# A change to a kernel

A Trainium2 kernel in Tile for eight cores. Each change is traced through the code before it is run; then its result is given, and at the end why.

## The inputs

From the reference program:

~~~python
D_MODEL = 1024
BATCH = 1
SEQ = 512
DEPTH = 2
CHUNK = 64
Q_BLOCK = 128
N_MIXERS = 2
N_CONV_LAYERS = (DEPTH + 1) // 2
N_ATTN_LAYERS = DEPTH // 2
CONV_WIDTH = 31
N_HEADS = 8
HEAD_DIM = D_MODEL // N_HEADS // 2
V_DIM = 2 * HEAD_DIM
N_GROUPS = 4
EXPERTS_PER_GROUP = 8
N_EXPERTS = N_GROUPS * EXPERTS_PER_GROUP
TOP_K = 2
D_EXPERT = D_MODEL // 2
ROW_BLOCK = 256
EPS = 1e-6
kernel_name = "hybrid_conv_diffattn_hmoe"
_drawn_inputs = setup_float32
def setup_float32(seed: int = 0) -> dict:
    key = jax.random.key(0)
    ks = iter(jax.random.split(key, 32))
    f32 = jnp.float32
    def nrm(shape, scale):
        return jax.random.normal(next(ks), shape, f32) * scale
    def gain(shape):
        return 1.0 + nrm(shape, 0.02)
    D, NC, NA = D_MODEL, N_CONV_LAYERS, N_ATTN_LAYERS
    return {
        "x": nrm((BATCH, SEQ, D), 1.0),
        "norm1_g": gain((DEPTH, D)),
        "norm2_g": gain((DEPTH, D)),
        "conv_w_in": nrm((NC, D, 2 * D), D ** -0.5),
        "conv_b_in": nrm((NC, 2 * D), 0.02),
        "conv_dw": nrm((NC, CONV_WIDTH, D), CONV_WIDTH ** -0.5),
        "conv_dw_b": nrm((NC, D), 0.02),
        "conv_ln_g": gain((NC, D)),
        "conv_ln_b": nrm((NC, D), 0.02),
        "conv_w_out": nrm((NC, D, D), D ** -0.5),
        "conv_b_out": nrm((NC, D), 0.02),
        "attn_w_qkv": nrm((NA, D, 3 * D), D ** -0.5),
        "attn_q_g": gain((NA, HEAD_DIM)),
        "attn_k_g": gain((NA, HEAD_DIM)),
        "attn_lq1": nrm((NA, HEAD_DIM), 0.1),
        "attn_lk1": nrm((NA, HEAD_DIM), 0.1),
        "attn_lq2": nrm((NA, HEAD_DIM), 0.1),
        "attn_lk2": nrm((NA, HEAD_DIM), 0.1),
        "attn_subln_g": gain((NA, V_DIM)),
        "attn_w_o": nrm((NA, D, D), D ** -0.5),
        "moe_w_grp": nrm((DEPTH, D, N_GROUPS), D ** -0.5),
        "moe_b_grp": nrm((DEPTH, N_GROUPS), 0.01),
        "moe_w_exp": nrm((DEPTH, D, N_EXPERTS), D ** -0.5),
        "moe_b_exp": nrm((DEPTH, N_EXPERTS), 0.01),
        "moe_w1": nrm((DEPTH, N_EXPERTS, D, D_EXPERT), D ** -0.5),
        "moe_w3": nrm((DEPTH, N_EXPERTS, D, D_EXPERT), D ** -0.5),
        "moe_w2": nrm((DEPTH, N_EXPERTS, D_EXPERT, D), D_EXPERT ** -0.5),
    }
def setup_float32(seed=0):
    import zlib
    import numpy as np
    out = dict(_drawn_inputs(seed))
    spreads = {}
    factors = {'attn_q_g': 4.045,
     'attn_k_g': 3.078,
     'attn_lq1': 5.234,
     'attn_subln_g': 2.832,
     'moe_b_grp': 8.0,
     'moe_b_exp': 3.95}
    for name, (base, spread) in spreads.items():
        noise = np.random.default_rng([zlib.crc32(name.encode()), seed]).standard_normal(out[name].shape)
        drawn = base * np.exp(spread * noise) if base else spread * noise
        out[name] = __import__('jax').numpy.asarray(drawn.astype(out[name].dtype))
    for name, factor in factors.items():
        out[name] = (out[name] * factor).astype(out[name].dtype)
    return out
def setup_inputs():
    return {k: jnp.asarray(v).astype(jnp.bfloat16) for k, v in setup_float32(0).items()}
~~~

## The kernel

This version passes the check below. Parts that the changes do not touch are left out, as marked.

~~~python
import math
import concourse.bass as bass
import concourse.tile as tile
from concourse import mybir
from concourse.kernels.custom_comms.mesh import (
    tile_mesh_allgather_device,
    tile_mesh_alltoall_device,
)
F32 = mybir.dt.float32
BF = mybir.dt.bfloat16
FH = mybir.dt.float16
I32 = mybir.dt.int32
AF = mybir.ActivationFunctionType
OP = mybir.AluOpType
AX = mybir.AxisListType
E8 = ("core_a", "core_b", "hbm")
GROUPS = [list(range(8))]
EPS = 1e-6
LAM_INIT = 0.8 - 0.6 * math.exp(-0.3)
ENGINES = [getattr(mybir.EngineType, n) for n in ("Pool", "Activation", "PE", "DVE", "SP")]
CW = 31
NDVE = 8
CAP = 64
D = 1024
K8 = 8
def input_shard_spec():
    return {
        "moe_w1": (None, E8, None, None),
        "moe_w3": (None, E8, None, None),
        "moe_w2": (None, E8, None, None),
        "conv_dw": (None, None, E8),
        "conv_dw_b": (None, E8),
    }
SET_EXP = "natural_log_exp_and_others"
SET_SILU = "silu_and_others"
SET_SIG = "sigmoid_and_others"
class Act:
    def __init__(self, tc):
        self.tc, self.nc = tc, tc.nc
        self.since, self.pre = [], None
    def _order(self, a, b):
        self.tc.add_manual_dep(
            a.ins,
            b.ins.name,
            mybir.DependencyInfo(mybir.DependencyClass.NoSync, mybir.DependencyReason.DATA),
            reason="activation table",
        )
    def table(self, name):
        i = self.nc.scalar.preload_act_table_set(name)
        for p in self.since + ([self.pre] if self.pre is not None else []):
            self._order(i, p)
        self.since, self.pre = [], i
    def fence(self):
        self.since, self.pre = [], None
    def _add(self, i):
        if self.pre is not None:
            self._order(i, self.pre)
        self.since.append(i)
        return i
    def activation(self, *a, **k):
        return self._add(self.nc.scalar.activation(*a, **k))
    def copy(self, *a, **k):
        return self._add(self.nc.scalar.copy(*a, **k))
class Kern:
    def __init__(self, tc, ins, outs):
        self.tc, self.nc, self.ins, self.out = tc, tc.nc, ins, outs[0]
        self.act = Act(tc)
        self.wq = []
    def ps(self, shape, dt=F32, name="p"):
        return self.psA.tile(shape, dt, tag="p", name=name)
    def pss(self, shape, dt=F32, name="s"):
        return self.psB.tile(shape, dt, tag="s", bufs=1, name=name)
    def rstd(self, out, ss, n):
        nc = self.nc
        lt = self.tmp.tile(list(out.shape), F32, tag="lnt%d" % out.free_size(), name="lnt")
        self.act.activation(lt[:], ss, AF.Ln, bias=self.eps[: out.shape[0], :], scale=1.0 / n)
        self.act.activation(out, lt[:], AF.Exp, scale=-0.5)
    def warm(self, src, n, after=None):
        for i in range(n):
            m = self.nc.tensor.matmul(self.wps[:, 0 : src.free_size()], self.ones128[:], src, start=True, stop=True)
            if after is not None:
                self.order(m, after)
    def order(self, a, b):
        self.tc.add_manual_dep(
            a.ins,
            b.ins.name,
            mybir.DependencyInfo(mybir.DependencyClass.NoSync, mybir.DependencyReason.DATA),
            reason="order",
        )
    def build(self):
        tc, nc, ins = self.tc, self.nc, self.ins
        from contextlib import ExitStack
        with ExitStack() as st:
            P = lambda name, bufs: st.enter_context(tc.sbuf_pool(name=name, bufs=bufs))
# ... lines 95 to 100 left out
            self.wps = self.psB.tile([128, 512], F32, tag="warm", name="wps")
# ... lines 102 to 106 left out
    def setup(self):
        tc, nc, ins = self.tc, self.nc, self.ins
        c = self.const
        scr = self.wpool.tile([128, 12288], BF, tag="w", name="scr")
# ... lines 111 to 113 left out
        sa = self.big.tile([128, 4096], BF, tag="a8", bufs=1, name="sa")
        sb = self.big.tile([128, 4096], BF, tag="b8", bufs=1, name="sb")
# ... lines 116 to 122 left out
        self.junk = self.big.tile([128, 2, D], BF, tag="xg", name="junk")
# ... lines 124 to 127 left out
        def ident(dt, name):
            t = c.tile([128, 128], dt, name=name)
            nc.gpsimd.memset(t[:], 1.0)
            nc.gpsimd.affine_select(
                out=t[:], in_=t[:], compare_op=OP.is_equal, fill=0.0, base=0, pattern=[[-1, 128]], channel_multiplier=1
            )
            return t
        self.ones128 = c.tile([128, 128], BF, name="ones128")
        nc.vector.memset(self.ones128[:], 1.0 / 128)
        self.zero = c.tile([128, 512], BF, name="zero")
# ... lines 138 to 140 left out
        rows = self.rows = c.tile([128, 128], BF, name="rows")
        rowb = self.rowb = c.tile([128, 128], BF, name="rowb")
# ... lines 143 to 161 left out
        self.w_in = self.big.tile([128, K8, 256], BF, tag="Y", name="w_in")
# ... lines 163 to 166 left out
        self.xo = c.tile([128, 512], BF, name="xo")
# ... lines 168 to 172 left out
        self.w_out = self.big.tile([128, K8, D], BF, tag="wo", name="w_out")
        for k in range(K8):
            self.wload(self.w_out[:, k, :], ins["conv_w_out"][0, k * 128 : k * 128 + 128, :])
        def bc(vec, name):
            t = c.tile([128, 512], BF, name=name)
            for h in range(2):
                nc.gpsimd.dma_start(
                    out=t[h * 64 : h * 64 + 64, :],
                    in_=vec[:, h * 512 : h * 512 + 512].to_broadcast([64, 512]),
                )
            return t
        self.b_out = bc(ins["conv_b_out"][0:1, :], "b_out")
        self.g2 = [bc(ins["norm2_g"][l : l + 1, :], "g2_%d" % l) for l in range(2)]
        self.g1 = bc(ins["norm1_g"][1:2, :], "g1")
        self.wr, self.br = [], []
        for l in range(2):
            w = self.tmp.tile([128, K8, 64], BF, tag=("hTo", "hown")[l], bufs=1, name="wr%d" % l)[:, :, 0:36]
            nc.gpsimd.dma_start(out=w[:, :, 0:4], in_=ins["moe_w_grp"][l].rearrange("(k p) n -> p k n", p=128))
            nc.gpsimd.dma_start(out=w[:, :, 4:36], in_=ins["moe_w_exp"][l].rearrange("(k p) n -> p k n", p=128))
            b = c.tile([128, 36], BF, name="br%d" % l)
            nc.gpsimd.dma_start(out=b[:, 0:4], in_=ins["moe_b_grp"][l : l + 1, :].to_broadcast([128, 4]))
            nc.gpsimd.dma_start(out=b[:, 4:36], in_=ins["moe_b_exp"][l : l + 1, :].to_broadcast([128, 32]))
            self.wr.append(w)
            self.br.append(b)
        lv = c.tile([128, 4, 64], BF, name="lv")
        for i, n in enumerate(["attn_lq1", "attn_lk1", "attn_lq2", "attn_lk2"]):
            nc.gpsimd.dma_start(out=lv[:, i, :], in_=ins[n][0:1, :].to_broadcast([128, 64]))
        self.lv = lv
        self.wqkv = c.tile([128, K8, 384], BF, name="wqkv")
        self.eps = c.tile([128, 1], F32, name="eps")
        nc.vector.memset(self.eps[:], EPS)
        self.mean_w = c.tile([128, 128], BF, name="mean_w")
        nc.vector.memset(self.mean_w[:], 1.0 / 1024)
        self.id_h = ident(FH, "id_h")
        self.ones_f = c.tile([128, 128], F32, name="ones_f")
        nc.vector.memset(self.ones_f[:], 1.0)
        self.msq_w = c.tile([128, 128], BF, name="msq_w")
        nc.vector.memset(self.msq_w[:], 0.25)
        self.pair = c.tile([128, 128], F32, name="pair")
        idf = self.id_f
        nc.vector.tensor_copy(self.pair[:], idf[:])
        nc.vector.tensor_copy(self.pair[0:64, 64:128], idf[0:64, 0:64])
        nc.vector.tensor_copy(self.pair[64:128, 0:64], idf[64:128, 64:128])
        self.E = c.tile([128, 64], BF, name="E")
        for p0 in (0, 64):
            nc.vector.tensor_copy(self.E[p0 : p0 + 64, :], idf[p0 : p0 + 64, p0 : p0 + 64])
        self.U = c.tile([128, 128], BF, name="U")
        self.ones0 = c.tile([128, 128], BF, name="ones0")
        nc.gpsimd.memset(self.U[:], 1.0)
        for h in range(2):
            s = self.U[:, h * 64 : h * 64 + 64]
            nc.gpsimd.affine_select(
                out=s, in_=s, compare_op=OP.is_ge, fill=0.0, base=-1, pattern=[[1, 64]], channel_multiplier=-1
            )
        nc.vector.memset(self.ones0[0:64, :], 1.0)
        nc.vector.memset(self.ones0[64:128, :], 0.0)
        self.blk64 = c.tile([128, 128], BF, name="blk64")
# ... lines 230 to 232 left out
        self.iota1 = c.tile([128, CAP], FH, name="iota1")
        nc.gpsimd.iota(self.iota1[:], [[1, CAP]], base=1, channel_multiplier=0, allow_small_or_imprecise_dtypes=True)
        self.mL = c.tile([128, 128], BF, name="mL")
        self.mR = c.tile([128, 64], BF, name="mR")
        nc.gpsimd.memset(self.mL[:], 0.0)
        for c0 in range(2):
            nc.gpsimd.memset(self.mL[c0 * 64 : c0 * 64 + 1, 0:64], 1.0)
        nc.gpsimd.memset(self.mR[:], -1e30)
    def wload(self, out, in_, after=None):
        i = self.nc.sync.dma_start(out=out, in_=in_)
        if after is not None:
            self.tc.add_manual_dep(
                i.ins,
                after.ins.name,
                mybir.DependencyInfo(mybir.DependencyClass.Sync, mybir.DependencyReason.DATA),
                reason="exchange first",
            )
        elif len(self.wq) >= 4:
            self.tc.add_manual_dep(
                i.ins,
                self.wq[-4].ins.name,
                mybir.DependencyInfo(mybir.DependencyClass.Sync, mybir.DependencyReason.DATA),
                reason="weights in flight",
            )
        self.wq.append(i)
    def load_experts(self, l):
        ins = self.ins
        res = []
        for e in range(4):
            w = self.wpool.tile([128, 12288], BF, tag="w", name="w%d%d" % (l, e))
            w1 = w[:, 0:4096].rearrange("p (k f) -> p k f", k=8)
            w3 = w[:, 4096:8192].rearrange("p (k f) -> p k f", k=8)
            w2 = w[:, 8192:12288].rearrange("p (k f) -> p k f", k=4)
            res.append((w1, w3, w2))
        def chunks():
            for e in range(4):
                for wt, n, step in zip(res[e], ("moe_w1", "moe_w3", "moe_w2"), (2, 2, 1)):
                    src = ins[n][l, e].rearrange("(k p) f -> p k f", p=128)
                    for k in range(0, wt.shape[1], step):
                        after = yield
                        self.wload(wt[:, k : k + step, :], src[:, k : k + step, :], after)
        it = chunks()
        next(it)
        return res, it
    def issue(self, it, n, after=None):
        for _ in range(n):
            try:
                it.send(after)
            except StopIteration:
                return
            after = None
    def conv(self):
        tc, nc, ins = self.tc, self.nc, self.ins
        c, tmp = self.const, self.tmp
        self.act.table(SET_EXP)
        xT = self.xT
        for t in range(4):
            tp = self.ps([128, 8, 128], BF, name="tpx")
            for k in range(K8):
                nc.tensor.transpose(tp[:, k, :], self.x_all[:, t, k * 128 : k * 128 + 128], self.id_bf[:])
            nc.vector.tensor_copy(xT[:, :, t * 128 : t * 128 + 128], tp[:])
        tp = self.pss([128, 128], BF, name="tp")
        lastt = nc.tensor.transpose(tp[:], self.rows[:], self.id_bf[:])
        cols = self.cols = c.tile([128, 128], F32, name="cols")
        nc.vector.tensor_copy(cols[:], tp[:])
        self.c_g1 = cols[:, 0:8]
        self.warm(self.zero[:], 4, lastt)
        tq = self.pss([128, 2, 128], BF, name="tq")
        for hh in range(2):
            for p0 in (0, 64):
                nc.tensor.transpose(tq[p0 : p0 + 64, hh, :], self.rows[:, hh * 64 : hh * 64 + 64], self.id_bf[:])
        NPE = CW - NDVE
        tap2 = c.tile([128, 2, NPE, 2], BF, name="tap2")
        nc.vector.tensor_copy(tap2[:], tq[:, :, 26 + NDVE : 26 + CW].unsqueeze(3).to_broadcast([128, 2, NPE, 2]))
        whi, wlo = self.wg[:, 0], self.wg[:, 1]
        for k in range(K8):
            self.whi_last = self.act.activation(
                whi[:, k, :], self.w_in[:, k, :], AF.Copy, scale=self.c_g1[:, k : k + 1]
            )
            nc.vector.scalar_tensor_tensor(
                wlo[:, k, :], self.w_in[:, k, :], self.c_g1[:, k : k + 1], whi[:, k, :], op0=OP.mult, op1=OP.subtract
            )
        ss = c.tile([128, 4], F32, name="ssx")
        rs = c.tile([128, 4], F32, name="rsx")
# ... lines 317 to 320 left out
        self.rstd(rs[:], ss[:], D)
        pa = self.ps([128, 512], name="pa")
        pg = self.ps([128, 512], name="pg")
        for k in range(K8):
            if k == 4:
                prs = self.ps([128, 512], name="prs")
                rr4 = tmp.tile([128, 4, 128], F32, tag="f512", bufs=4, name="rr4")
                for t in range(4):
                    rr = rr4[:, t, :]
                    nc.vector.tensor_scalar(rr, self.ones_f[:], rs[:, t : t + 1], None, op0=OP.mult)
                    lastp = nc.tensor.matmul(
                        prs[:, t * 128 : t * 128 + 128], rr, self.id_f[:], start=True, stop=True, skip_group_check=True
                    )
            for i, w in enumerate((whi, wlo)):
                st = dict(start=k == 0 and i == 0, stop=k == 7 and i == 1)
                nc.tensor.matmul(pg[:], w[:, k, 128:256], xT[:, k, :], **st)
                lastp = nc.tensor.matmul(pa[:], w[:, k, 0:128], xT[:, k, :], **st)
        self.dg = self.big.tile([128, 2 * NPE, 64], BF, tag="pp", name="dg")
        nc.vector.tensor_tensor(
# ... lines 340 to 343 left out
        )
        tp = self.pss([128, 128], BF, name="tpb")
        nc.tensor.transpose(tp[:], self.rowb[:], self.id_bf[:])
        colb = c.tile([128, 128], F32, name="colb")
        nc.vector.tensor_copy(colb[:], tp[:])
        self.c_lng = colb[:, 8:16]
        self.c_lnb = colb[:, 16:24]
        self.qg = c.tile([128, 1], F32, name="qg")
        nc.vector.tensor_scalar(self.qg[:], colb[:, 58:59], 0.125, None, op0=OP.mult)
        self.kg = colb[:, 59:60]
        self.sg = c.tile([128, 1], F32, name="sg")
        nc.vector.tensor_scalar(self.sg[:], colb[:, 60:61], 1.0 - LAM_INIT, None, op0=OP.mult)
        for l in range(2):
            w = c.tile([128, K8, 36], F32, name="wrg%d" % l)
            nc.gpsimd.tensor_tensor(
                w[:],
                self.wr[l],
# ... lines 361 to 364 left out
        rsb = tmp.tile([128, 512], F32, tag="f512", bufs=4, name="rsb")
# ... lines 366 to 368 left out
        gv = tmp.tile([128, 512], F32, tag="f512", bufs=4, name="gv")
        av = tmp.tile([128, 512], F32, tag="f512", bufs=4, name="av")
        sg = tmp.tile([128, 512], F32, tag="f512", bufs=4, name="sg")
        PAD = CW - 1
# ... lines 373 to 390 left out
        acc = tmp.tile([128, 512], F32, tag="f512", bufs=4, name="acc")
# ... lines 392 to 423 left out
        mean = tmp.tile([128, 64], F32, tag="mean", bufs=1, name="mean")
        nm2 = tmp.tile([128, 64], F32, tag="nm2", bufs=1, name="nm2")
        var = tmp.tile([128, 64], F32, tag="var", bufs=1, name="var")
        rl = tmp.tile([128, 64], F32, tag="rl", bufs=1, name="rl")
# ... lines 428 to 430 left out
        lt = tmp.tile([128, 64], F32, tag="lt64", bufs=1, name="lt64")
# ... lines 432 to 435 left out
        z = tmp.tile([128, 8, 64], F32, tag="f512", bufs=4, name="z")
# ... lines 437 to 440 left out
        s32 = tmp.tile([128, 8, 64], F32, tag="f512", bufs=4, name="s32")
        shi, slo = self.shi, self.slo
        py = self.ps([128, 512], name="py")
# ... lines 444 to 454 left out
        xb = tmp.tile([128, 512], F32, tag="f512", bufs=4, name="xb")
        nc.gpsimd.tensor_tensor(xb[:], self.xo[:], self.b_out[:], op=OP.add)
        self.xr = c.tile([128, 512], F32, name="xr")
# ... lines 458 to 460 left out
    def proj(self, py, parts, w):
        nc = self.nc
        n, first = len(parts), None
        for k in range(8):
            for i, s in enumerate(parts):
                for h in range(2):
# ... lines 467 to 474 left out
                    first = first or m
        return first
    def norm_own(self, g, name):
        nc, tmp = self.nc, self.tmp
        ss = tmp.tile([128, 2], F32, tag="ss1", name="ss1")
        junk = tmp.tile([128, 512], BF, tag="junk5", bufs=1, name="junk5")
        pt = self.pss([128, 1], name="pt")
        for i in range(2):
            cs = slice(i * 256, i * 256 + 256)
            self.act.activation(junk[:, cs], self.xr[:, cs], AF.Square, accum_out=ss[:, i : i + 1])
        for i in range(2):
            nc.tensor.matmul(pt[:], self.pair[:], ss[:, i : i + 1], start=i == 0, stop=i == 1)
        rs = tmp.tile([128, 1], F32, tag="rs1", name="rs1")
        self.rstd(rs[:], pt[:], D)
        h = tmp.tile([128, 512], FH, tag="hown", bufs=1, name=name)
        def half(i):
            cs = slice(i * 256, i * 256 + 256)
            return nc.vector.scalar_tensor_tensor(h[:, cs], self.xr[:, cs], rs[:], g[:, cs], op0=OP.mult, op1=OP.mult)
        return h, rs, half
    def own_T(self, h):
        nc = self.nc
        tp = self.ps([128, 4, 128], FH, name="tph")
        for j in range(4):
            nc.tensor.transpose(tp[:, j, :], h[:, j * 128 : j * 128 + 128], self.id_h[:])
        hT = self.tmp.tile([128, 4, 128], FH, tag="hTo", bufs=1, name="hTo")
        nc.vector.tensor_copy(hT[:], tp[:])
        return hT
    def logits(self, l):
        nc, tmp = self.nc, self.tmp
        pl = self.ps([128, 36], name="pl")
        hd = tmp.tile([128, 8, 64], F32, tag="hd", bufs=1, name="hd")
        for j2 in range(2):
            tp = self.ps([128, 2, 128], F32, name="tph")
            for j in range(2):
                c0 = (j2 * 2 + j) * 128
                nc.tensor.transpose(tp[:, j, :], self.xr[:, c0 : c0 + 128], self.id_f[:])
            for d in range(2):
                ot, it = hd[:, d * 4 + j2 * 2 : d * 4 + j2 * 2 + 2, :], tp[:, :, d * 64 : d * 64 + 64]
                nc.vector.tensor_copy(ot, it)
        ks = (0, 1, 4, 5, 2, 3, 6, 7)
        for k in ks:
            for d in range(2):
                nc.tensor.matmul(
# ... lines 518 to 521 left out
                    stop=k == ks[-1],
                    skip_group_check=True,
                )
        return pl
    def route(self, l, pl, rs):
        nc, tmp = self.nc, self.tmp
        T = lambda n, w=1: tmp.tile([128, w], F32, tag=n, name=n, bufs=1)
        lg = T("lg", 36)
        nc.vector.scalar_tensor_tensor(lg[:], pl[:], rs[:], self.br[l][:], op0=OP.mult, op1=OP.add)
        ngm = T("ngm")
        nc.vector.reduce_max(ngm[:], lg[:, 0:4], axis=AX.X, negate=True)
        pen = T("pen", 4)
        nc.vector.tensor_scalar(pen[:], lg[:, 0:4], ngm[:], 0.0, op0=OP.add, op1=OP.is_lt)
# ... lines 535 to 556 left out
        )
        gates = T("gates", 32)
        rden = T("rden")
        nc.vector.reciprocal(rden[:], sm[:])
        self.last_gate = nc.vector.tensor_scalar(gates[:], exm[:], rden[:], rgs[:], op0=OP.mult, op1=OP.mult)
        return gates
    def onehot(self, pos2, n, name):
        nc = self.nc
        P = self.big.tile([128, n, CAP], FH, tag="pp", name="P" + name)
        step = n // 2
        for i in range(0, n, step):
            self.last_eq = nc.vector.tensor_tensor(
                P[:, i : i + step, :].rearrange("p n (a b) -> p n a b", b=2),
                pos2[:, i : i + step, :].unsqueeze(2).to_broadcast([128, step, CAP // 2, 2]),
                self.iota1[:].rearrange("p (a b) -> p a b", b=2).unsqueeze(1).to_broadcast([128, step, CAP // 2, 2]),
                op=OP.is_equal,
            )
        return P
    def moe(self, l):
        tc, nc, ins = self.tc, self.nc, self.ins
        c, tmp = self.const, self.tmp
# ... lines 578 to 580 left out
        else:
            W = self.W1
        pl = self.logits(l)
        h, rs, half = self.norm_own(self.g2[l], "h2")
        hall = self.big.tile([128, 8, 512], FH, tag="a8", bufs=1, name="hall")
        def send(i):
            cs = slice(i * 256, i * 256 + 256)
            tile_mesh_allgather_device(
                tc, hall[:, :, cs], h[:, cs], "R p f -> S p R f", replica_groups=GROUPS, stream="hall%d" % i
            )
        half(0)
# ... lines 592 to 594 left out
        gr = tmp.tile([128, 8, 4], F32, tag="gr", bufs=1, name="gr")
# ... lines 596 to 599 left out
        m = tmp.tile([128, 8, 4], BF, tag="m", bufs=1, name="m")
        got = nc.vector.tensor_scalar(m[:], gr[:], 0.0, None, op0=OP.is_gt)
        if l == 0:
            self.issue(it, 99, got)
        pp = self.pss([128, 8, 4], name="pp")
        nc.tensor.matmul(pp[:], self.U[:], m[:], start=True, stop=False, skip_group_check=True)
        for s in range(1, 8):
            nc.tensor.matmul(
                pp[:, s:8, :], self.ones0[:], m[:, 0 : 8 - s, :], start=False, stop=s == 7, skip_group_check=True
            )
        posm = tmp.tile([128, 32], F32, tag="posm", bufs=1, name="posm")
        pos2 = tmp.tile([128, 32, 2], FH, tag="pos2", bufs=1, name="pos2")
        flat = lambda t: t[:].rearrange("p r e -> p (r e)")
        b2 = lambda t: flat(t).unsqueeze(2).to_broadcast([128, 32, 2])
        nc.vector.scalar_tensor_tensor(pos2[:], b2(pp), 1.0, b2(m), op0=OP.add, op1=OP.mult)
        nc.vector.scalar_tensor_tensor(posm[:], flat(pp), 1.0, flat(m), op0=OP.add, op1=OP.mult)
        P = self.onehot(pos2, 32, "m")
        gate = self.last_eq
        grh = tmp.tile([64, 8, 4], FH, tag="grh", bufs=1, name="grh")
        nc.vector.tensor_copy(grh[:], gr[0:64, :, :])
        pn = self.pss([128, 4], name="pn")
        for r in range(8):
            nc.tensor.matmul(pn[:], self.ones0[:], m[:, r, :], start=r == 0, stop=r == 7)
        cf = tmp.tile([1, 12], F32, tag="cf", bufs=1, name="cf")
        ci = tmp.tile([1, 5], I32, tag="ci", bufs=1, name="ci")
        cmpj = tmp.tile([1, 4, 7], F32, tag="cmpj", bufs=1, name="cmpj")
# ... lines 626 to 635 left out
        nc.vector.tensor_scalar(cf[:, 4:5], cf[:, 7:8], cf[:, 6:7], 5.0, op0=OP.max, op1=OP.min)
        nc.vector.tensor_copy(ci[:], cf[:, 0:5])
        P4 = P[:].rearrange("p (r e) c -> p r (e c)", e=4)
        xg = self.big.tile([128, 8, 4, CAP], FH, tag="xg", name="xg")
        self.gather(hall, P4, 4, xg)
        if l == 0:
            wq = ins["attn_w_qkv"][0].rearrange("(k p) n -> p k n", p=128)
            for a in range(3):
                self.wload(
                    self.wqkv[:, :, a * 128 : a * 128 + 128],
                    wq[:, :, bass.ds(self.pid * 128 + a * 1024, 128)],
                    after=gate if a == 0 else None,
                )
            self.w_o = self.big.tile([128, K8, D], BF, tag="wo", name="w_o")
            for k in range(K8):
                self.wload(self.w_o[:, k, :], ins["attn_w_o"][0, k * 128 : k * 128 + 128, :])
        GT = self.big.tile([128, 2, 8, 64], FH, tag="GT", name="GT")
        gps = self.pss([128, 2, 4], name="gps")
        gsl = tmp.tile([128, 2], F32, tag="gsl", bufs=1, name="gsl")
        Y = self.big.tile([128, 2, D], BF, tag="Y", name="Y")
        for ep in range(2):
            hid = []
            for e in (2 * ep, 2 * ep + 1):
                hid.append(self.ffn_in(W[e], lambda k, e=e: xg[:, k, e, :]))
                if e == 2:
                    case = nc.values_load(ci[0:1, 4:5], min_val=0, max_val=5)
                    tc.switch_hint({en: case for en in ENGINES}, 6, label="rounds%d" % l)
            pair = lambda r: P4[0:64, r, ep * 128 : ep * 128 + 128]
            tp = self.ps([128, 8, 64], FH, name="tpg")
            for r in range(8):
                nc.tensor.transpose(tp[:, r, :], pair(r), self.id_h[0:64, 0:64])
                nc.tensor.matmul(
                    gps[:, ep, :], pair(r), grh[:, r, :], start=r == 0, stop=r == 7, skip_group_check=True
                )
            nc.vector.tensor_copy(GT[:, ep, :, :], tp[:])
            for i in range(2):
                sl = slice(i * 64, i * 64 + 64)
                nc.vector.tensor_copy(gsl[sl, ep : ep + 1], gps[sl, ep, 2 * ep + i : 2 * ep + i + 1])
            yp = [self.ps([128, 512], name="yp%d" % h2) for h2 in range(2)]
            for f in range(4):
                for h2 in range(2):
                    for i in range(2):
                        nc.tensor.matmul(
                            yp[h2][i * 64 : i * 64 + 64, :],
                            hid[i][:, f, :],
                            W[2 * ep + i][2][:, f, h2 * 512 : h2 * 512 + 512],
                            start=f == 0,
                            stop=f == 3,
                            skip_group_check=True,
                        )
            g1 = gsl[:, ep : ep + 1]
            nc.vector.tensor_scalar(Y[:, ep, 0:512], yp[0][:], g1, None, op0=OP.mult)
            self.act.activation(Y[:, ep, 512:1024], yp[1][:], AF.Copy, scale=g1)
        part = self.big.tile([128, 8, 512], BF, tag="b8", bufs=1, name="part")
        self.act.fence()
        for arm in tc.Switch(case, 6, hint="rounds%d" % l):
            extra = None
            if 1 <= arm <= 4:
                extra = self.extra_round(W, arm - 1, posm, grh, hall)
            self.combine(GT, Y, extra, part)
            if arm == 5:
                for e in range(4):
                    nv = nc.values_load(ci[0:1, e : e + 1], min_val=0, max_val=7)
                    with tc.For_i(0, nv, 1) as _:
                        self.combine(None, None, self.extra_round(W, e, posm, grh, hall), part)
        self.act.fence()
        if l == 0:
            one = tmp.tile([1, 1], F32, tag="one", bufs=1, name="one")
            self.act.copy(one[:], part[0:1, 0, 0:1])
            self.act.table(SET_EXP)
        recv = self.big.tile([128, 8, 512], BF, tag="a8", bufs=1, name="recv")
        nh = 2
        w = 512 // nh
        for c0 in range(nh):
            cs = slice(c0 * w, c0 * w + w)
            tile_mesh_alltoall_device(
                tc, recv[:, :, cs], part[:, :, cs], replica_groups=GROUPS, stream="sum%d" % c0
            )
        for c0 in range(nh):
            cs = slice(c0 * w, c0 * w + w)
            pr = self.ps([128, w], name="pr")
            for r in range(8):
                nc.tensor.matmul(pr[:], self.id_bf[:], recv[:, r, cs], start=r == 0, stop=r == 7)
            if l == 0:
                i = nc.vector.tensor_tensor(self.xr[:, cs], self.xr[:, cs], pr[:], op=OP.add)
                if c0 == 1:
                    self.W1, self.it1 = self.load_experts(1)
                    self.issue(self.it1, 3, i)
                    self.warm(recv[:, 7, :], 2)
            else:
                self.finish(c0, w, pr)
    def gather(self, hall, P, ne, xg):
        nc = self.nc
        n = ne * CAP
        for j in range(4):
            pgs = [self.ps([128, n], name="pgt%d" % h2) for h2 in range(2)]
            for r in range(8):
                for h2 in range(2):
                    sl = slice(h2 * 64, h2 * 64 + 64)
                    nc.tensor.matmul(
                        pgs[h2][:],
                        hall[sl, r, j * 128 : j * 128 + 128],
                        P[sl, r, :],
                        start=r == 0,
                        stop=r == 7,
                    )
            nc.vector.tensor_copy(xg[:, j, :, :].rearrange("p e c -> p (e c)"), pgs[0][:])
            self.act.copy(xg[:, 4 + j, :, :].rearrange("p e c -> p (e c)"), pgs[1][:])
    def ffn_in(self, We, xk):
        nc, tmp = self.nc, self.tmp
        w1, w3, _ = We
        pf = self.ps([128, 2, 4, CAP], name="pf")
        for i, w in enumerate((w1, w3)):
            for f in range(4):
                for k in range(8):
                    nc.tensor.matmul(
                        pf[:, i, f, :],
                        w[:, k, f * 128 : f * 128 + 128],
                        xk(k),
                        start=k == 0,
                        stop=k == 7,
                        skip_group_check=True,
                    )
        sl = tmp.tile([128, 4, CAP], F32, tag="sl", name="sl")
        self.act.activation(sl[:], pf[:, 0, :, :], AF.Silu)
        hid = tmp.tile([128, 4, CAP], BF, tag="hid", bufs=4, name="hid")
        nc.vector.tensor_tensor(hid[:], sl[:], pf[:, 1, :, :], op=OP.mult)
        return hid
    def extra_round(self, W, e, posm, grh, hall):
        nc, tmp = self.nc, self.tmp
        pe = posm[:].rearrange("p (r e) -> p r e", e=4)[:, :, e]
        nc.vector.tensor_scalar(pe, pe, -float(CAP), None, op0=OP.add)
        pos2 = tmp.tile([128, 8, 2], FH, tag="posx", bufs=1, name="posx")
        nc.vector.tensor_copy(pos2[:], pe.unsqueeze(2).to_broadcast([128, 8, 2]))
        P = self.onehot(pos2, 8, "x")
        xg = self.big.tile([128, 8, 1, CAP], FH, tag="xg", name="xgx")
        self.gather(hall, P, 1, xg)
        hid = self.ffn_in(W[e], lambda k: xg[:, k, 0, :])
        GT = tmp.tile([128, 8, 64], FH, tag="GTx", bufs=1, name="GTx")
        nc.gpsimd.memset(GT[64:128], 0.0)
        tp = self.ps([64, 8, 64], FH, name="tpgx")
        gps = self.pss([64, 1], name="gpsx")
        for r in range(8):
            nc.tensor.transpose(tp[:, r, :], P[0:64, r, :], self.id_h[0:64, 0:64])
            nc.tensor.matmul(gps[:], P[0:64, r, :], grh[:, r, e : e + 1], start=r == 0, stop=r == 7, skip_group_check=True)
        nc.vector.tensor_copy(GT[0:64], tp[:])
        g1 = tmp.tile([64, 1], F32, tag="gslx", bufs=1, name="gslx")
        nc.vector.tensor_copy(g1[:], gps[:])
        Y = tmp.tile([128, D], BF, tag="Yx", bufs=1, name="Yx")
        nc.gpsimd.memset(Y[64:128], 0.0)
        for h2 in range(2):
            yp = self.ps([64, 512], name="ypx")
            for f in range(4):
                nc.tensor.matmul(
                    yp[:], hid[:, f, :], W[e][2][:, f, h2 * 512 : h2 * 512 + 512], start=f == 0, stop=f == 3
                )
            if h2:
                self.act.activation(Y[0:64, 512:1024], yp[:], AF.Copy, scale=g1[:])
            else:
                nc.vector.tensor_scalar(Y[0:64, 0:512], yp[:], g1[:], None, op0=OP.mult)
        return GT, Y
    def combine(self, GT, Y, extra, part):
        nc = self.nc
        ops = []
        if GT is None:
            ops.append((None, None))
        else:
            ops += [(GT[:, ep], Y[:, ep]) for ep in range(2)]
        if extra is not None:
            ops.append((extra[0], extra[1]))
        for s in range(8):
            po = self.ps([128, 512], name="po")
            for i, (g, y) in enumerate(ops):
                st = dict(start=i == 0, stop=i == len(ops) - 1, skip_group_check=True)
                if g is None:
                    nc.tensor.matmul(po[:], self.id_bf[:], part[:, s, :], **st)
                    continue
                for h2 in range(2):
                    nc.tensor.matmul(
                        po[h2 * 64 : h2 * 64 + 64, :], g[:, s, :], y[:, h2 * 512 : h2 * 512 + 512], **st
                    )
            if s % 2:
                self.act.copy(part[:, s, :], po[:])
            else:
                nc.vector.tensor_copy(part[:, s, :], po[:])
    def attn(self):
        tc, nc, ins = self.tc, self.nc, self.ins
        c, tmp = self.const, self.tmp
        T = lambda n, w=1: tmp.tile([128, w], F32, tag=n, name=n)
        lp = tmp.tile([128, 64], F32, tag="lp", name="lp")
# ... lines 826 to 834 left out
        nc.vector.tensor_scalar(nlam[:], nlam[:], -LAM_INIT, None, op0=OP.add)
        h, _, half = self.norm_own(self.g1, "h1")
        half(0)
        half(1)
        hT = self.own_T(h)
        self.warm(hT[:].rearrange("p j t -> p (j t)"), 12)
        hTa = self.big.tile([128, 8, 4, 2, 64], FH, tag="a8", bufs=1, name="hTa")
# ... lines 842 to 848 left out
        qT = c.tile([128, 512], FH, name="qT")
        kT = c.tile([128, 512], FH, name="kT")
        v = c.tile([128, 4, 128], FH, name="v")
        pk = self.ps([128, 512], name="pk")
        pq = self.ps([128, 512], name="pq")
        sk = tmp.tile([128, 512], BF, tag="sqq", name="sk")
        sq = tmp.tile([128, 512], BF, tag="sqq", name="sq")
        first = None
        def mm(p, a, k):
            return nc.tensor.matmul(
                p[:],
                self.wqkv[:, k, a * 128 : a * 128 + 128],
                hTa[:, :, k % 4, k // 4, :],
                start=k == 0,
                stop=k == 7,
                skip_group_check=True,
            )
        def norm(p, sqs, dst, g, cs):
            n = cs.stop - cs.start
            pss = self.ps([128, n], name="pssq")
            nc.tensor.matmul(pss[:], self.blk64[:], sqs[:, cs], start=True, stop=True)
            rq = tmp.tile([128, n], F32, tag="f512", bufs=4, name="rq")
            self.act.activation(rq[:], pss[:], AF.Ln, bias=self.eps[:])
            self.act.activation(rq[:], rq[:], AF.Exp, scale=-0.5)
            nc.vector.scalar_tensor_tensor(dst[:, cs], p[:, cs], g, rq[:], op0=OP.mult, op1=OP.mult)
        for k in range(8):
# ... lines 875 to 877 left out
        for k in range(4):
            mm(pq, 0, k)
        norm(pk, sk, kT, self.kg, slice(0, 512))
        for k in range(4, 8):
            mm(pq, 0, k)
        for cs in (slice(256, 512), slice(0, 256)):
            self.act.activation(sq[:, cs], pq[:, cs], AF.Square)
            norm(pq, sq, qT, self.qg[:], cs)
        self.issue(self.it1, 99, first)
        pv = self.ps([128, 4, 128], name="pv")
        for t in range(4):
            for k in range(8):
                for i in range(2):
                    nc.tensor.matmul(
# ... lines 892 to 895 left out
                        stop=k == 7,
                        skip_group_check=True,
                    )
        osend = self.big.tile([128, 8, 64], FH, tag="os", name="osend")
        def scores(b):
            n = 128 * (b + 1)
            pr = []
            for cc in range(2):
                sl = slice(cc * 64, cc * 64 + 64)
                psc = self.ps([128, n], name="psc%d" % cc)
                nc.tensor.matmul(
# ... lines 907 to 913 left out
                p = tmp.tile([128, 512], FH, tag="p%d" % cc, name="p%d" % cc)
# ... lines 915 to 918 left out
        def mix(b, pr):
            dws = []
            for cc, (p, rsum) in enumerate(pr):
                w = T("w%d" % cc)
                nc.vector.reciprocal(w[:], rsum[:])
                dw = tmp.tile([128, 128], FH, tag="dw%d" % cc, name="dw%d" % cc)
# ... lines 925 to 940 left out
            aT = tmp.tile([128, 4, 128], FH, tag="aT", name="aT")
# ... lines 942 to 945 left out
            return aT
        def av(b, aT):
            po = self.ps([128, 128], name="poa")
            for i in range(b + 1):
                nc.tensor.matmul(po[:], v[:, i, :], aT[:, i, :], start=i == 0, stop=i == b)
            return po
        def subln(b, po):
            so = tmp.tile([128, 128], BF, tag="so", name="so")
            self.act.activation(so[:], po[:], AF.Square)
            pso = self.pss([128, 128], name="pso")
            nc.tensor.matmul(pso[:], self.ones128[:], so[:], start=True, stop=True)
            ro = tmp.tile([128, 128], F32, tag="ro", name="ro")
            self.act.activation(ro[:], pso[:], AF.Ln, bias=self.eps[:])
            self.act.activation(ro[:], ro[:], AF.Exp, scale=-0.5)
            nc.vector.scalar_tensor_tensor(
                osend[:, 2 * b : 2 * b + 2, :].rearrange("p s t -> p (s t)"), po[:], self.sg[:], ro[:], op0=OP.mult, op1=OP.mult
            )
# ... lines 963 to 979 left out
        orecv = self.big.tile([128, 8, 64], FH, tag="or", name="orecv")
        tile_mesh_alltoall_device(tc, orecv[:], osend[:], replica_groups=GROUPS)
        self.warm(osend[:].rearrange("p s t -> p (s t)"), 7)
        py = self.ps([128, 512], name="pyo")
# ... lines 984 to 987 left out
    def finish(self, c0, w, pr):
        tc, nc = self.tc, self.nc
        cs = slice(c0 * w, c0 * w + w)
        xo = self.tmp.tile([128, w], BF, tag="xout", bufs=2, name="xout%d" % c0)
        nc.vector.tensor_tensor(xo[:], self.xr[:, cs], pr[:], op=OP.add)
        if c0 == 0:
            self.xa = self.big.tile([128, 2, 8, 256], BF, tag="wo", name="xa")
# ... lines 995 to 1001 left out
def kernel(tc: tile.TileContext, ins: dict, outs: list) -> None:
    nc = tc.nc
    k = Kern(tc, ins, outs)
    with tc.sbuf_pool(name="thr", bufs=1) as tp:
        k.thr = tp.tile([1, 7], F32, name="thr")
        nc.gpsimd.iota(k.thr[:], [[CAP, 7]], base=CAP, channel_multiplier=0, allow_small_or_imprecise_dtypes=True)
        k.build()
~~~

## The check

Each version is built for the chip and then run in the instruction-level simulator with its race detector on. The run must end, and the outputs must be finite and agree with the reference within bounds. A version can fail by a data race, a semaphore race, a deadlock, NaN or inf, wrong values, a read of memory that it has not written, or a refusal by the build. The simulator fills memory that was never written with NaN and refuses most reads of bytes that still belong to an earlier tile. Tile gives a tile its slot at its first write; tiles of one tag take their slots in the order in which the code first writes them, while other ready work may be reordered; a deadlock over slots is found when the kernel is built. The race detector takes semaphore waits and drains, with what follows from them, as order. Queue order serves between TensorE's matmuls and transposes, except in the row-tile case below; on another engine it does not order a compute instruction's write after an earlier compute instruction's read, whatever the distance. It also counts as data races, when nothing orders them, two engines on one PSUM bank and 32-partition quadrant, reads included; two matmuls from different row tiles of one tiling mode into one bank and quadrant; and two Pool instructions in which different Q7 cores both read or both write the same 16 partitions, the cores being counted from each operand's start partition. A wait on an engine's compute instruction covers its earlier compute instructions. Most reads of SBUF or PSUM bytes last written under another tensor's name are refused, padding included.

## Change 1, to the kernel above

~~~diff
--- before.py
+++ after.py
@@ -275,12 +275,15 @@
         next(it)
         return res, it
     def issue(self, it, n, after=None):
+        left = 4
         for _ in range(n):
             try:
                 it.send(after)
             except StopIteration:
                 return
-            after = None
+            left -= 1
+            if left == 0:
+                after = None
     def conv(self):
         tc, nc, ins = self.tc, self.nc, self.ins
         c, tmp = self.const, self.tmp
@@ -560,9 +563,9 @@
         nc.vector.reciprocal(rden[:], sm[:])
         self.last_gate = nc.vector.tensor_scalar(gates[:], exm[:], rden[:], rgs[:], op0=OP.mult, op1=OP.mult)
         return gates
-    def onehot(self, pos2, n, name):
+    def onehot(self, pos2, n, name, tag="pp"):
         nc = self.nc
-        P = self.big.tile([128, n, CAP], FH, tag="pp", name="P" + name)
+        P = (self.big if tag == "pp" else self.tmp).tile([128, n, CAP], FH, tag=tag, name="P" + name)
         step = n // 2
         for i in range(0, n, step):
             self.last_eq = nc.vector.tensor_tensor(
@@ -650,27 +653,24 @@
             for k in range(K8):
                 self.wload(self.w_o[:, k, :], ins["attn_w_o"][0, k * 128 : k * 128 + 128, :])
         GT = self.big.tile([128, 2, 8, 64], FH, tag="GT", name="GT")
-        gps = self.pss([128, 2, 4], name="gps")
         gsl = tmp.tile([128, 2], F32, tag="gsl", bufs=1, name="gsl")
         Y = self.big.tile([128, 2, D], BF, tag="Y", name="Y")
-        for ep in range(2):
-            hid = []
-            for e in (2 * ep, 2 * ep + 1):
-                hid.append(self.ffn_in(W[e], lambda k, e=e: xg[:, k, e, :]))
-                if e == 2:
-                    case = nc.values_load(ci[0:1, 4:5], min_val=0, max_val=5)
-                    tc.switch_hint({en: case for en in ENGINES}, 6, label="rounds%d" % l)
+        part = self.big.tile([128, 8, 512], BF, tag="b8", bufs=1, name="part")
+        def enter(ep):
+            return [self.ffn_in(W[e], lambda k, e=e: xg[:, k, e, :]) for e in (2 * ep, 2 * ep + 1)]
+        def leave(ep, hid):
             pair = lambda r: P4[0:64, r, ep * 128 : ep * 128 + 128]
             tp = self.ps([128, 8, 64], FH, name="tpg")
+            gps = self.pss([128, 4], name="gps")
             for r in range(8):
                 nc.tensor.transpose(tp[:, r, :], pair(r), self.id_h[0:64, 0:64])
                 nc.tensor.matmul(
-                    gps[:, ep, :], pair(r), grh[:, r, :], start=r == 0, stop=r == 7, skip_group_check=True
+                    gps[:], pair(r), grh[:, r, :], start=r == 0, stop=r == 7, skip_group_check=True
                 )
             nc.vector.tensor_copy(GT[:, ep, :, :], tp[:])
             for i in range(2):
                 sl = slice(i * 64, i * 64 + 64)
-                nc.vector.tensor_copy(gsl[sl, ep : ep + 1], gps[sl, ep, 2 * ep + i : 2 * ep + i + 1])
+                nc.vector.tensor_copy(gsl[sl, ep : ep + 1], gps[sl, 2 * ep + i : 2 * ep + i + 1])
             yp = [self.ps([128, 512], name="yp%d" % h2) for h2 in range(2)]
             for f in range(4):
                 for h2 in range(2):
@@ -686,18 +686,24 @@
             g1 = gsl[:, ep : ep + 1]
             nc.vector.tensor_scalar(Y[:, ep, 0:512], yp[0][:], g1, None, op0=OP.mult)
             self.act.activation(Y[:, ep, 512:1024], yp[1][:], AF.Copy, scale=g1)
-        part = self.big.tile([128, 8, 512], BF, tag="b8", bufs=1, name="part")
+        leave(0, enter(0))
+        case = nc.values_load(ci[0:1, 4:5], min_val=0, max_val=5)
         self.act.fence()
-        for arm in tc.Switch(case, 6, hint="rounds%d" % l):
+        for arm in tc.Switch(case, 6):
+            hid = enter(1)
             extra = None
             if 1 <= arm <= 4:
-                extra = self.extra_round(W, arm - 1, posm, grh, hall)
+                xr = self.extra_in(W, arm - 1, posm, hall)
+            leave(1, hid)
+            if 1 <= arm <= 4:
+                extra = self.extra_out(W, arm - 1, grh, *xr)
             self.combine(GT, Y, extra, part)
             if arm == 5:
                 for e in range(4):
                     nv = nc.values_load(ci[0:1, e : e + 1], min_val=0, max_val=7)
                     with tc.For_i(0, nv, 1) as _:
-                        self.combine(None, None, self.extra_round(W, e, posm, grh, hall), part)
+                        extra = self.extra_out(W, e, grh, *self.extra_in(W, e, posm, hall))
+                        self.combine(None, None, extra, part)
         self.act.fence()
         if l == 0:
             one = tmp.tile([1, 1], F32, tag="one", bufs=1, name="one")
@@ -761,38 +767,46 @@
         hid = tmp.tile([128, 4, CAP], BF, tag="hid", bufs=4, name="hid")
         nc.vector.tensor_tensor(hid[:], sl[:], pf[:, 1, :, :], op=OP.mult)
         return hid
-    def extra_round(self, W, e, posm, grh, hall):
+    def extra_in(self, W, e, posm, hall):
         nc, tmp = self.nc, self.tmp
         pe = posm[:].rearrange("p (r e) -> p r e", e=4)[:, :, e]
         nc.vector.tensor_scalar(pe, pe, -float(CAP), None, op0=OP.add)
         pos2 = tmp.tile([128, 8, 2], FH, tag="posx", bufs=1, name="posx")
         nc.vector.tensor_copy(pos2[:], pe.unsqueeze(2).to_broadcast([128, 8, 2]))
-        P = self.onehot(pos2, 8, "x")
-        xg = self.big.tile([128, 8, 1, CAP], FH, tag="xg", name="xgx")
+        P = self.onehot(pos2, 8, "x", "p0")
+        xg = tmp.tile([128, 8, 1, CAP], FH, tag="p1", name="xgx")
         self.gather(hall, P, 1, xg)
         hid = self.ffn_in(W[e], lambda k: xg[:, k, 0, :])
-        GT = tmp.tile([128, 8, 64], FH, tag="GTx", bufs=1, name="GTx")
-        nc.gpsimd.memset(GT[64:128], 0.0)
-        tp = self.ps([64, 8, 64], FH, name="tpgx")
-        gps = self.pss([64, 1], name="gpsx")
+        return P, hid
+    def extra_out(self, W, e, grh, P, hid):
+        nc, tmp = self.nc, self.tmp
+        GT = tmp.tile([128, 8, 64], FH, tag="aT", name="GTx")
+        tp = self.ps([128, 8, 64], FH, name="tpgx")
+        gps = self.pss([128, 1], name="gpsx")
         for r in range(8):
-            nc.tensor.transpose(tp[:, r, :], P[0:64, r, :], self.id_h[0:64, 0:64])
-            nc.tensor.matmul(gps[:], P[0:64, r, :], grh[:, r, e : e + 1], start=r == 0, stop=r == 7, skip_group_check=True)
-        nc.vector.tensor_copy(GT[0:64], tp[:])
-        g1 = tmp.tile([64, 1], F32, tag="gslx", bufs=1, name="gslx")
+            for p0 in (0, 64):
+                sl = slice(p0, p0 + 64)
+                nc.tensor.transpose(tp[sl, r, :], P[0:64, r, :], self.id_h[0:64, 0:64])
+                nc.tensor.matmul(
+                    gps[sl, :], P[0:64, r, :], grh[:, r, e : e + 1], start=r == 0, stop=r == 7, skip_group_check=True
+                )
+        nc.vector.tensor_copy(GT[:], tp[:])
+        g1 = tmp.tile([128, 1], F32, tag="gslx", bufs=1, name="gslx")
         nc.vector.tensor_copy(g1[:], gps[:])
-        Y = tmp.tile([128, D], BF, tag="Yx", bufs=1, name="Yx")
-        nc.gpsimd.memset(Y[64:128], 0.0)
-        for h2 in range(2):
-            yp = self.ps([64, 512], name="ypx")
-            for f in range(4):
+        Y = tmp.tile([128, 512], BF, tag="sqq", name="Yx")
+        yp = self.ps([128, 512], name="ypx")
+        w2 = W[e][2]
+        for f in range(4):
+            for h2 in range(2):
                 nc.tensor.matmul(
-                    yp[:], hid[:, f, :], W[e][2][:, f, h2 * 512 : h2 * 512 + 512], start=f == 0, stop=f == 3
+                    yp[h2 * 64 : h2 * 64 + 64, :],
+                    hid[:, f, :],
+                    w2[:, f, h2 * 512 : h2 * 512 + 512],
+                    start=f == 0,
+                    stop=f == 3,
+                    skip_group_check=True,
                 )
-            if h2:
-                self.act.activation(Y[0:64, 512:1024], yp[:], AF.Copy, scale=g1[:])
-            else:
-                nc.vector.tensor_scalar(Y[0:64, 0:512], yp[:], g1[:], None, op0=OP.mult)
+        nc.vector.tensor_scalar(Y[:], yp[:], g1[:], None, op0=OP.mult)
         return GT, Y
     def combine(self, GT, Y, extra, part):
         nc = self.nc
@@ -802,7 +816,7 @@
         else:
             ops += [(GT[:, ep], Y[:, ep]) for ep in range(2)]
         if extra is not None:
-            ops.append((extra[0], extra[1]))
+            ops.append(extra)
         for s in range(8):
             po = self.ps([128, 512], name="po")
             for i, (g, y) in enumerate(ops):
@@ -811,9 +825,12 @@
                     nc.tensor.matmul(po[:], self.id_bf[:], part[:, s, :], **st)
                     continue
                 for h2 in range(2):
-                    nc.tensor.matmul(
-                        po[h2 * 64 : h2 * 64 + 64, :], g[:, s, :], y[:, h2 * 512 : h2 * 512 + 512], **st
-                    )
+                    if extra is not None and g is extra[0]:
+                        sl = slice(h2 * 64, h2 * 64 + 64)
+                        gy = g[sl, s, :], y[sl, :]
+                    else:
+                        gy = g[:, s, :], y[:, h2 * 512 : h2 * 512 + 512]
+                    nc.tensor.matmul(po[h2 * 64 : h2 * 64 + 64, :], *gy, **st)
             if s % 2:
                 self.act.copy(part[:, s, :], po[:])
             else:
~~~

### Trace

**Step 1: the hunks.**
- `issue`: `after` now goes to the first four `send`s instead of one; touches the weight DMAs on the sync queue.
- `onehot`: optional tag; any tag other than `"pp"` takes the tile from `tmp`.
- `moe`: the body splits into `enter` and `leave`. `gps` becomes `[128,4]` per `ep` in tag `s` (one slot). `part` is declared earlier. Pair 1 moves into the Switch arms. The hint is dropped and `values_load` of `case` comes later.
- `extra_in`/`extra_out`: P, xg, GTx and Yx move to tags `p0`, `p1`, `aT` and `sqq`. Both partition halves are filled and the Pool memsets go.
- `combine`: the extra operand uses 64-row slices `g[sl, s, :]`, `y[sl, :]`.

**Step 2: `issue`.** Can the sends go wrong? `next(it)` stops the generator at `after = yield`, so each `send(after)` issues one DMA. With n=99 and `got`, sends 1 to 4 carry `got` (left 4,3,2,1, then 0), and send 5 carries None and takes the `self.wq[-4]` dependency. With n=3 all three carry `i`, and the later `issue(self.it1, 99, first)` starts again at four. Each `after` instruction is traced before the DMA, and none of them needs those weights: `got` comes from the all-to-all of gates, `i` from the residual add, `first` from attention. No cycle arises. Chunks 2 to 4 lose only their throttle; the destinations are still guarded by Tile's own slot dependencies.

**Step 3: `gps` and the one slot of tag `s`.** Ep 0 writes `[128,4]` with eight matmuls, start at r=0, and VectorE copies `gps[0:64, 0:1]` and `gps[64:128, 1:2]`. Ep 1 takes columns 2 and 3. The old index was `gps[sl, ep, 2*ep+i]`, so the same values are read. The ep 1 tile waits only for ep 0's two copies. `gpsx` comes after ep 1's copies. `extra_in` uses no tag `s` tile, so nothing holds the slot across a later request.

**Step 4: data carried into the arms.** Each arm now reads `xg`, `P4`, `grh` and `W[2]`, `W[3]`. Could an arm's own tiles displace them? The old extra round put P in `pp` and xg in `xg`, where Pm and xg live; the new one uses `p0` and `p1`, so it asks for no slot that Pm or xg holds. GT, Y and gsl are written half before and half in every arm (`GT[:, 1]`, `Y[:, 1]`, `gsl[:, 1:2]`), and arms 0 to 5 all call `enter(1)` and `leave(1)`, so whichever arm runs, both halves exist before `combine`.

**Step 5: `hid` and PSUM slots.** Tag `hid` has four slots: pair 0 takes two, pair 1 two, and the extra hid is the fifth. It reuses expert 0's slot, last read by the `yp` matmuls of `leave(0)`, already traced. Good. In tag `p`, every `pf`, `pgt`, `tpg`, `yp` is evacuated by copies that need no later `p` tile; interleaving `extra_in` before `leave(1)` leaves only SBUF tiles live. The number of `p` slots is in omitted `build` lines, but two simultaneously held tiles plus `tpg` matches the earlier demand. In arm 5 each loop trip uses one P, xg, GTx, Yx and hid, all consumed within the trip.

**Step 6: reused tag sizes.** P is 8·64·2 = 1024 B per partition, `p0` holds `[128,512]` FH = 1024 B. xg is 1024 B in `p1`. GTx is 1024 B in `aT` (4·128·2). Yx is 512·2 = 1024 B in `sqq`. No request passes `bufs`, as in attention. No growth, so no space sum.

**Step 7: `extra_out`, writers before readers.** For r = 0, 3, 7 and p0 = 0, 64, the transpose of `P[0:64, r, :]` fills `tp[p0:p0+64, r, :]`; all 128 partitions by 512 fp16 are written before `tensor_copy(GT[:], tp[:])`. `gps[0:64]` and `gps[64:128]` are two open groups in one bank. Does the start of the second clear the first? The Trainium skill's PSUM page limits the clear on trn2 to the bank times the 32-partition quadrants written: 0,1 against 2,3, so neither loses a sum. Both come from row tile 0. The fp16 transposes write 64 unit-step elements, an even run. `yp[h2*64:…]` fills all partitions over f=0..3, and Yx is fully written by one VectorE op with `g1` over 128 partitions. The dropped memsets had zeroed rows 64 to 127; those rows now hold real data, so nothing unwritten is read.

**Step 8: values in `combine`.** For s and h2=1, lhsT is `GTx[64:128, s, :]` (slot by token) and rhs is `Yx[64:128, :]`, which holds output columns 512 to 1023. The target is `po[64:128]`, the half for those columns. For h2=0 the same with 0:64. Old code contracted 128 rows with 64 zero rows; the sum is equal. `g is extra[0]` compares the tile object; the pair entries are fresh slices `GT[:, ep]`, so they take the other branch. In arm 5, `g is None` continues first, copying part through the identity into `po` with start; the extra then accumulates with stop. The FH by BF mix is the same pairing the pair entries use.

**Step 9: row tiles.** The extra pair uses row tile 0 into quadrants 0,1 and row tile 64 into quadrants 2,3 of one bank. The skill's PSUM page forbids different row tiles of one mode in one bank and quadrant; these quadrants are disjoint. Is the 64-row matmul at row 64 unordered after the 128-row matmuls into `po[64:128]`? Those occupy all rows, including 64 to 127, in another tiling mode, so the stated race term (one tiling mode) does not apply; and the skill has matmuls starting and completing in program order. The next `s` takes another slot or one released by its evacuation copy. Operands both begin at partition 64 and output at 64, a legal tile position. A small doubt stays about how the detector orders mixed row sizes.

**Step 10: activation table and control.** Silu now runs in every arm after `self.act.fence()`. Pair 0's Silu precedes the Switch, and the passing extra round already ran Silu within an arm; no table load is traced between. The preload line itself is left out. The following `self.act.copy(one[:], part[0:1, 0, 0:1])` reads arm output, so `table(SET_EXP)` stays behind it. `case` is loaded after `leave(0)`, from `ci` written long before. SP has every pair 1 weight DMA issued before the branch, so an arm's PE can wait on them without SP being held.

**Step 11: weighing.** No certain fault was found. The riskiest new access is the split accumulation `nc.tensor.matmul(po[h2 * 64 : h2 * 64 + 64, :], *gy, **st)`, closed by `sl = slice(h2 * 64, h2 * 64 + 64)`, which keeps each row tile in its own quadrants. The forecast is a pass, with the remaining doubt on mixed row tiles.

Verdict before the run: it passes the check (chance of passing: 80 in 100).

### Result

The version passed the check.

## Why change 1 passed

A near version deadlocked:

~~~text
concourse.bass_interp.DeadlockException: Deadlock detected!
Tile gpsx_1655 (needed by I-1657, InstMatmult from kernel.py::790) is waiting for a slot of tag 's' of pool 'psB' (bufs=1); all of that tag's slots are held by gps_896.
Tile po_1742 (needed by I-1743, InstMatmult from kernel.py::833) is waiting for a slot of tag 'p' of pool 'psA' (bufs=6); all of that tag's slots are held by po_1702, po_1710, po_1718, po_1726, po_1734, ypx_1692.
If the tiles on a line above must be live at the same time, raise bufs= for their tag or give some of them another tag.
[cut]
~~~

From that version to this one:

~~~diff
--- before.py
+++ after.py
@@ -654,5 +654,4 @@
                 self.wload(self.w_o[:, k, :], ins["attn_w_o"][0, k * 128 : k * 128 + 128, :])
         GT = self.big.tile([128, 2, 8, 64], FH, tag="GT", name="GT")
-        gps = self.pss([128, 2, 4], name="gps")
         gsl = tmp.tile([128, 2], F32, tag="gsl", bufs=1, name="gsl")
         Y = self.big.tile([128, 2, D], BF, tag="Y", name="Y")
@@ -663,13 +662,14 @@
             pair = lambda r: P4[0:64, r, ep * 128 : ep * 128 + 128]
             tp = self.ps([128, 8, 64], FH, name="tpg")
+            gps = self.pss([128, 4], name="gps")
             for r in range(8):
                 nc.tensor.transpose(tp[:, r, :], pair(r), self.id_h[0:64, 0:64])
                 nc.tensor.matmul(
-                    gps[:, ep, :], pair(r), grh[:, r, :], start=r == 0, stop=r == 7, skip_group_check=True
+                    gps[:], pair(r), grh[:, r, :], start=r == 0, stop=r == 7, skip_group_check=True
                 )
             nc.vector.tensor_copy(GT[:, ep, :, :], tp[:])
             for i in range(2):
                 sl = slice(i * 64, i * 64 + 64)
-                nc.vector.tensor_copy(gsl[sl, ep : ep + 1], gps[sl, ep, 2 * ep + i : 2 * ep + i + 1])
+                nc.vector.tensor_copy(gsl[sl, ep : ep + 1], gps[sl, 2 * ep + i : 2 * ep + i + 1])
             yp = [self.ps([128, 512], name="yp%d" % h2) for h2 in range(2)]
             for f in range(4):
~~~

The fragile place is tag `s` of `psB`, which has `bufs=1`, now that `leave(1, hid)` sits inside every Switch arm and `extra_out` asks for `gpsx` in the same arm. What keeps it right is `gps = self.pss([128, 4], name="gps")` inside `leave`. Each call makes its own tile, and its last accesses are the two `gsl` copies of that call, so the slot is free before the same arm's `gpsx`.

In the near version one `gps` of `[128, 2, 4]` was made before the split and written through `gps[:, ep, :]` in `leave(1)` of all six arms. The deciding rule is Tile's: a tile is released only after all its accessors. In the first arm with an extra round (likely arm 1) `gpsx_1655` therefore waits for `gps_896`, whose remaining accessors lie in later arms, which come after that arm. The message names this pair directly. Its second line is likely a consequence: `ypx_1692` is scaled by `g1`, copied from `gpsx`, and five `po` tiles cannot finish without the extra term, which fills all six `p` slots.

Before change 1 both uses of `gps` came ahead of the Switch, so `gpsx` found the slot free. The near version gave no program, so nothing reached a chip.

The trace in hindsight. The forecast was right. Step 3 decided it: each `gps` has its copies before `gpsx`. It closed the risk only within one arm and never asked what a tile shared by several arms would do, which is what the near version's deadlock shows.

Step 5 is false in "the extra hid is the fifth": in the order of the code, two tiles come from `enter(0)`, two from arm 0, two from arm 1, so the first extra `hid` is the seventh. Its close still holds: the first four have been read by then, and arm 1's own two, which `leave(1)` reads only later, leave two of the four slots.

Step 5 also guessed at the omitted `p` count, which the message gives as `bufs=6`; step 10 leans on a left-out table preload. Step 1 is false in "`values_load` of `case` comes later": it used to follow `ffn_in` of expert 2, and it now precedes `enter(1)`, so it comes earlier in the code. The pass settles step 9's doubt over mixed row sizes, for the simulator, only if the run took an arm with an extra round, which is not printed.

To carry over. When code is moved into Switch arms, check for each tile made outside them and still used inside whether an arm also requests a slot of that tile's tag: with one slot, a tile used by later arms cannot be released in time. Make the tile inside the arm, as `leave` does here.
